# A change to a kernel

A Trainium2 kernel in Tile. Each change is traced through the code before it is run; then its result is given, and at the end why.

## The inputs

From the reference program:

~~~python
D_MODEL = 1024
BATCH = 1
SEQ = 1024
DEPTH = 1
CHUNK = 64
D_MIX = D_MODEL
CONV_WIDTH = D_MIX // 2
CONV_GROUPS = 8
CONV_K = 3
HGRN_WIDTH = D_MIX - CONV_WIDTH
HGRN_HEADS = 4
HGRN_DK = HGRN_WIDTH // HGRN_HEADS
HGRN_DV = HGRN_WIDTH // HGRN_HEADS
N_PROJ_SLOTS = 7
PROJ_WIDTH = 3 * CONV_WIDTH + 4 * HGRN_WIDTH
MEM_LEN = 256
XATTN_HEADS = 4
XATTN_HEAD_DIM = D_MODEL // XATTN_HEADS
N_GROUPS = 4
EXPERTS_PER_GROUP = 4
N_EXPERTS = N_GROUPS * EXPERTS_PER_GROUP
TOPK_IN_GROUP = 2
D_EXPERT = D_MODEL // 2
EPS = 1e-6
kernel_name = "hymba_conv_hgrn2_xattn_hiermoe_block"
_drawn_inputs = setup_inputs
def setup_inputs(seed: int = 0) -> dict:
    key = jax.random.key(seed)
    ks = jax.random.split(key, 24)
    f32 = jnp.float32
    def nrm(k, shape, scale):
        return jax.random.normal(k, shape, f32) * scale
    def gain(k, shape):
        return 1.0 + 0.02 * jax.random.normal(k, shape, f32)
    return {
        "x": jax.random.normal(ks[0], (BATCH, SEQ, D_MODEL), f32),
        "mem": jax.random.normal(ks[1], (BATCH, MEM_LEN, D_MODEL), f32),
        "mix_norm": gain(ks[2], (DEPTH, D_MODEL)),
        "w_in": nrm(ks[3], (DEPTH, D_MODEL, PROJ_WIDTH), D_MODEL ** -0.5),
        "conv_w": nrm(ks[4], (DEPTH, CONV_K, CONV_WIDTH), CONV_K ** -0.5),
        "hgrn_lb": jax.random.normal(ks[5], (DEPTH + 1, HGRN_WIDTH), f32),
        "hgrn_norm": gain(ks[6], (DEPTH, HGRN_WIDTH)),
        "w_out": nrm(ks[7], (DEPTH, D_MIX, D_MODEL), D_MIX ** -0.5),
        "xattn_norm": gain(ks[8], (DEPTH, D_MODEL)),
        "mem_norm": gain(ks[9], (DEPTH, D_MODEL)),
        "w_q": nrm(ks[10], (DEPTH, D_MODEL, D_MODEL), D_MODEL ** -0.5),
        "w_kv": nrm(ks[11], (DEPTH, D_MODEL, 2 * D_MODEL), D_MODEL ** -0.5),
        "w_o": nrm(ks[12], (DEPTH, D_MODEL, D_MODEL), D_MODEL ** -0.5),
        "ffn_norm": gain(ks[13], (DEPTH, D_MODEL)),
        "w_group": nrm(ks[14], (DEPTH, D_MODEL, N_GROUPS), D_MODEL ** -0.5),
        "b_group": nrm(ks[15], (DEPTH, N_GROUPS), 0.01),
        "w_expert": nrm(ks[16], (DEPTH, D_MODEL, N_EXPERTS), D_MODEL ** -0.5),
        "b_expert": nrm(ks[17], (DEPTH, N_EXPERTS), 0.01),
        "w_gate": nrm(ks[18], (DEPTH, N_EXPERTS, D_MODEL, D_EXPERT), D_MODEL ** -0.5),
        "w_up": nrm(ks[19], (DEPTH, N_EXPERTS, D_MODEL, D_EXPERT), D_MODEL ** -0.5),
        "w_down": nrm(ks[20], (DEPTH, N_EXPERTS, D_EXPERT, D_MODEL), D_EXPERT ** -0.5),
        "final_norm": gain(ks[21], (D_MODEL,)),
    }
def setup_inputs(seed=0):
    import zlib
    import numpy as np
    out = dict(_drawn_inputs(seed))
    spreads = {}
    factors = {'hgrn_norm': 3.512,
     'xattn_norm': 7.599,
     'mem_norm': 8.0,
     'ffn_norm': 2.733,
     'b_group': 64.0,
     'b_expert': 24.082,
     'final_norm': 7.539}
    for name, (base, spread) in spreads.items():
        noise = np.random.default_rng([zlib.crc32(name.encode()), seed]).standard_normal(out[name].shape)
        drawn = base * np.exp(spread * noise) if base else spread * noise
        out[name] = __import__('jax').numpy.asarray(drawn.astype(out[name].dtype))
    for name, factor in factors.items():
        out[name] = (out[name] * factor).astype(out[name].dtype)
    return out
~~~

## The kernel

This version passes the check below. Parts that the changes do not touch are left out, as marked.

~~~python
from collections import deque
from contextlib import ExitStack
import concourse.bass as bass
import concourse.tile as tile
from concourse import mybir
from concourse._compat import with_exitstack
F32 = mybir.dt.float32
F32R = mybir.dt.float32r
BF16 = mybir.dt.bfloat16
I32 = mybir.dt.int32
U32 = mybir.dt.uint32
U8 = mybir.dt.uint8
AF = mybir.ActivationFunctionType
ALU = mybir.AluOpType
AX = mybir.AxisListType
PE = mybir.EngineType.PE
ACT = mybir.EngineType.Activation
DVE = mybir.EngineType.DVE
PSUM = bass.MemoryType.PSUM
POOL = mybir.EngineType.Pool
DRAM = bass.MemoryType.DRAM
P = 128
T = 1024
D = 1024
NT = T // P
ND = D // P
HALF = 512
M = 256
NH = 4
NE = 16
DE = 512
EPS = 1e-6
N_SLOTS = 48
STEP = 1.5 * 2.0 ** 30
RAW = 8
ORDER = [4 * g + j for j in range(4) for g in range(4)]
LEVELS = (1, 2, 4, 8, 16, 32, 64)
ALIGNED = 16
NM = 4
V_MIX, V_XAT, V_MEM, V_FFN, V_CONV, V_LB, V_HN = 0, 8, 16, 24, 32, 44, 52
V_N = 56
C_BASE = 3 * P
C_PCOL = C_BASE + NE
C_BLANK = C_PCOL + NT
C_BIAS = C_BLANK + 1
C_NEVER = C_BIAS + 24
C_WR = C_NEVER + NT * 8
C_N = C_WR + ND * 24
MODES = "ABABABAB"
START = 12
FILL = 2
LAG = 2
class Slots:
    def __init__(self, pool, prefix, n, shape):
        self.pool, self.prefix, self.shape = pool, prefix, list(shape)
        self.free = deque(range(n))
        self.held = {}
    def get(self, dt=F32, shape=None):
        i = self.free.popleft()
        t = self.pool.tile(list(shape or self.shape), dt, tag=f"{self.prefix}{i}", bufs=1, name=f"{self.prefix}{i}")
        self.held[id(t)] = (i, t)
        return t
    def put(self, *tiles):
        for t in tiles:
            self.free.append(self.held.pop(id(t))[0])
    def left(self):
        return len(self.free)
@with_exitstack
def block_kernel(ctx: ExitStack, tc: tile.TileContext, A):
    nc = tc.nc
    act, dve, pool, pe, sp = nc.scalar, nc.vector, nc.gpsimd, nc.tensor, nc.sync
    HS = [slice(0, HALF), slice(HALF, T)]
    cut = lambda i: slice(i * P, (i + 1) * P)
    const = ctx.enter_context(tc.tile_pool(name="const", bufs=1))
    small = ctx.enter_context(tc.tile_pool(name="small", bufs=2))
    slots = Slots(ctx.enter_context(tc.tile_pool(name="slots", bufs=1)), "s", N_SLOTS, (P, T))
    banks = Slots(ctx.enter_context(tc.tile_pool(name="banks", bufs=1, space=PSUM)), "b", 8, (P, HALF))
    half = Slots(ctx.enter_context(tc.tile_pool(name="half", bufs=1)), "h", 3, (P, HALF))
    dram = ctx.enter_context(tc.tile_pool(name="dram", bufs=1, space=DRAM))
    now = [0.0]
    sides = []
    def spent(ns):
        now[0] += ns
    def side(gen, wait=0.0):
        s = [now[0] + wait, gen]
        sides.append(s)
        return s
    def step(s):
        try:
            gap = next(s[1])
            s[0] = now[0] + gap
            return True
        except StopIteration:
            sides.remove(s)
            return False
    def advance(ns):
        spent(ns)
        for s in list(sides):
            if s in sides and now[0] >= s[0]:
                step(s)
    def finish(s):
        while s in sides:
            step(s)
    ident = const.tile([P, P], F32, name="ident")
    vecs = const.tile([P, V_N], F32, name="vecs")
    ones = const.tile([P, P], F32, name="ones")
    warm = const.tile([P, 1], F32, name="warm")
    mhalf = const.tile([P, 8], F32, name="mhalf")
    tri_b = const.tile([P, P], BF16, name="tri_b")
    ones_b = const.tile([P, P], BF16, name="ones_b")
    base_b = const.tile([P, NE], BF16, name="base_b")
# ... lines 112 to 116 left out
    def busy(ps, n, after=None):
        for i in range(n):
            pe.matmul(ps[:, i % 2 * M:(i % 2 + 1) * M], ones_b if after is None else after, ones.bitcast(BF16),
                      start=True, stop=True)
    NX = T + P
    y_dram = dram.tile([8, P, T], F32, name="y_dram")
    h3d = dram.tile([NX, D], F32, name="h3d")
    acd = dram.tile([NX, D], F32, name="acd")
    def split_hi(hi, src, scale=None):
        if scale is None:
            act.copy(hi, src)
        else:
            act.activation(hi, src, AF.Copy, scale=scale)
    def split_lo(hi, lo, src, scale=None, eng=None):
        if scale is None:
            (eng or dve).tensor_tensor(lo, src, hi.bitcast(F32), op=ALU.subtract)
        else:
            dve.scalar_tensor_tensor(lo, src, scale, hi.bitcast(F32), op0=ALU.mult, op1=ALU.subtract)
    def split(hi, lo, src, scale=None):
        split_hi(hi, src, scale)
        split_lo(hi, lo, src, scale)
    def rstd_cols(out, ss, n):
        w = ss.shape[1]
        pool.tensor_scalar(out, ss, 1.0 / n, EPS, op0=ALU.mult, op1=ALU.add)
        pool.tensor_tensor(out, out, mhalf[:, 0:w], op=ALU.pow)
    class Stream:
        def __init__(self):
            self.jobs, self.flying, self.ready, self.half = deque(), deque(), {}, None
            self.limit, self.reserve, self.clock, self.depth, self.whole = 3, 0, 0.0, 2, False
            self.n, self.pooled, self.raw = 0, (), None
        def add(self, key, src, scale=None):
            self.jobs.append((key, src, scale))
        def load(self):
            while self.jobs and len(self.flying) < self.depth and (self.raw or self.raw is None and slots.left() > self.reserve):
                key, src, scale = self.jobs.popleft()
                w = slots.get() if self.raw is None else self.raw.popleft()
                sp.dma_start(w, src)
                self.clock = max(self.clock, now[0] + 2000.0) + 1500.0
                self.flying.append((key, w, scale, self.clock))
        def high(self):
            key, w, scale, _ = self.flying.popleft()
            hi, lo = slots.get(F32R), slots.get(F32R)
            split_hi(hi, w, scale)
            self.half = (key, w, scale, hi, lo)
        def low(self):
            key, w, scale, hi, lo = self.half
            self.half = None
            self.n += 1
            split_lo(hi, lo, w, scale, pool if self.n % 12 in self.pooled else dve)
            self.spare(w)
            self.ready[key] = (hi, lo)
            self.load()
        def spare(self, *ws):
            if self.raw is None:
                slots.put(*ws)
            else:
                self.raw.extend(ws)
        def run(self):
            while True:
                self.load()
                if self.half:
                    self.low()
                    yield 0.0
                elif (self.flying and (self.whole or now[0] >= self.flying[0][3]) and len(self.ready) < self.limit
                        and slots.left() >= 2 + self.reserve):
                    self.high()
                    if self.whole:
                        self.low()
                        yield 0.0
                    else:
                        yield 1200.0
                else:
                    yield 0.0
        def get(self, key):
            while key not in self.ready:
                self.load()
                if not self.half:
                    self.high()
                self.low()
            return self.ready[key]
        def drop(self, key):
            slots.put(*self.ready.pop(key))
    W = Stream()
    side(W.run())
    def products(ps, lh, ll, rh, rl, first, last):
        pe.matmul(ps, lh, rh, start=first, stop=False)
        pe.matmul(ps, lh, rl, start=False, stop=False)
        pe.matmul(ps, ll, rh, start=False, stop=last)
    def transposes(src, half):
        pt = banks.get()
        for c in range(4):
            pe.transpose(pt[:, cut(c)], src[:, cut(half * 4 + c)], ident)
        spent(440)
        return pt
    CB, CC, CX, HQ, HF, HI, HG = 0, 4, 8, 12, 16, 20, 24
    SEQ = [CC, CX, CB]
# ... lines 213 to 217 left out
    def load_x(k):
        xr = slots.get()
        for hs in HS:
            sp.dma_start(xr[:, hs], A["xT"][:, k, hs])
        xh[k], xl[k] = slots.get(F32R), slots.get(F32R)
        return xr
    def split_x(k, xr):
        for hs in HS:
            split(xh[k][:, hs], xl[k][:, hs], xr[:, hs], vecs[:, V_MIX + k:V_MIX + k + 1])
        slots.put(xr)
# ... lines 228 to 233 left out
    def load_w0(c):
        for i in SEQ[:2]:
            sp.dma_start(w0[i][0][:, c], A["w_in"][i][:, c])
    def split_w0(c):
        for i in SEQ[:2]:
            w, hi, lo = w0[i]
            split(hi[:, c], lo[:, c], w[:, c])
# ... lines 241 to 268 left out
    ssx = const.tile([P, NT], F32, name="ssx")
    rx = const.tile([P, NT], F32, name="rx")
    rbc = slots.get()
    lb = const.tile([P, 4], F32, name="lb")
    oml = const.tile([P, 4], F32, name="oml")
# ... lines 274 to 277 left out
    def begin():
        mx = small.tile([P, 4], F32, name="mx")
        e0 = small.tile([P, 4], F32, name="e0")
        e1 = small.tile([P, 4], F32, name="e1")
# ... lines 282 to 323 left out
    def proj_mm(ps, i, k, hf):
        wh, wl = W.ready[("in", i)]
        products(ps, wh[:, cut(k)], wl[:, cut(k)], xh[k][:, HS[hf]], xl[k][:, HS[hf]], k == 0, k == ND - 1)
# ... lines 327 to 350 left out
        cw = lambda tap: vecs[:, V_CONV + tap * 4 + j:V_CONV + tap * 4 + j + 1]
# ... lines 352 to 381 left out
        def gates():
            act.activation(f, z, AF.Sigmoid)
            yield 1300.0
            act.activation(k, z, AF.Sigmoid, scale=-1.0)
            slots.put(z)
            dve.tensor_scalar(f, f, oml[:, c], lb[:, c], op0=ALU.mult, op1=ALU.add)
            yield 1300.0
            dve.tensor_scalar(k, k, oml[:, c], None, op0=ALU.mult)
# ... lines 390 to 395 left out
        def silu():
            act.activation(sg, gg, AF.Sigmoid)
            yield 1300.0
            dve.tensor_tensor(gg, gg, sg, op=ALU.mult)
            slots.put(sg)
# ... lines 401 to 405 left out
    def hgrn(h, f, k, q, vt, gg):
# ... lines 407 to 430 left out
        for li, w in enumerate(LEVELS):
# ... lines 432 to 435 left out
            for c in range(NT):
# ... lines 437 to 439 left out
                else:
                    for b in range(64 // w):
                        n, p = c * 64 // w + b, 2 * b * w
                        pe.matmul(pl[p:p + w, c * w:(c + 1) * w], k4[:, n, 0, :], q4[:, n, 1, :], start=True, stop=True)
            spent(1712 if w < ALIGNED else 880)
            tv = tot[:, 0:2 * nb].rearrange("p (n two) -> p n two", two=2)
            dve.tensor_tensor(k4[:, :, 0, :], k4[:, :, 0, :], tv[:, :, 1:2].to_broadcast([P, nb, w]), op=ALU.mult)
            dve.tensor_tensor(q4[:, :, 1, :], q4[:, :, 1, :], tv[:, :, 0:1].to_broadcast([P, nb, w]), op=ALU.mult)
            nt_ = slots.get(F32, (P, HALF))
            dve.tensor_tensor(nt_[:, 0:nb], tv[:, :, 0], tv[:, :, 1], op=ALU.mult)
            if w < ALIGNED:
                dve.copy_predicated(sc.rearrange("p (n w) -> p n w", w=2 * w)[:, :, w:2 * w],
                                    masks[:, li * HALF:(li + 1) * HALF].rearrange("p (n w) -> p n w", w=w),
                                    pl.rearrange("p (n w) -> p n w", w=w))
            else:
                for p in range(0, P, 2 * w):
                    act.copy(sc[p:p + w].rearrange("p (c t) -> p c t", t=P)[:, :, p + w:p + 2 * w],
# ... lines 457 to 462 left out
        for hf in range(2):
            pt = transposes(k, hf)
            act.copy(kn[:, HS[hf]], pt)
            banks.put(pt)
            yield 1300.0
        slots.put(k)
        S = slots.get()
        for hf in range(2):
            pv = banks.get()
            for c in range(4 - hf):
                cs = cut(hf * 4 + c)
                pe.matmul(pv[:, cut(c)], kn[:, cs], vn[:, cs], start=True, stop=True)
            spent(880)
            for c in range(4 - hf):
                i = hf * 4 + c
                if i == 0:
                    dve.tensor_copy(S[:, cut(0)], pv[:, cut(0)])
                else:
                    dve.scalar_tensor_tensor(S[:, cut(i)], S[:, cut(i - 1)], tot[:, i:i + 1], pv[:, cut(c)],
                                             op0=ALU.mult, op1=ALU.add)
# ... lines 483 to 487 left out
        sso = small.tile([P, NT], F32, tag="sso", name="sso")
        ro = small.tile([P, NT], F32, tag="ro", name="ro")
        po = []
        for hf in range(2):
            po.append(banks.get())
            for c in range(4):
                i = hf * 4 + c
                pe.matmul(po[hf][:, cut(c)], sc[:, cut(i)], vn[:, cut(i)], start=True, stop=(i == 0))
                if i > 0:
                    pe.matmul(po[hf][:, cut(c)], q[:, cut(i)], S[:, cut(i - 1)], start=False, stop=True)
            spent(1750)
            for c in range(4):
# ... lines 500 to 512 left out
        for hf in range(2):
            pt = transposes(on, hf)
            dve.scalar_tensor_tensor(y[:, HS[hf]], pt, vecs[:, V_HN + h:V_HN + h + 1], gg[:, HS[hf]],
                                     op0=ALU.mult, op1=ALU.mult)
            banks.put(pt)
            yield 1300.0
        slots.put(on, gg)
# ... lines 520 to 526 left out
    for h in range(4):
        st = hgrn_inputs(h)
        if hs_ is not None:
            finish(hs_)
        hs_ = side(hgrn(h, *st))
# ... lines 532 to 544 left out
    for e in range(8):
        W.add(("o", e), A["w_o"][e])
    for s, e in enumerate(ORDER):
        for k in range(ND):
            W.add(("gu", e, k), A["w_gu"][e, k])
        if s > 0:
            for k in range(4):
                W.add(("dn", ORDER[s - 1], k), A["w_dn"][ORDER[s - 1], k])
    for k in range(4):
        W.add(("dn", ORDER[-1], k), A["w_dn"][ORDER[-1], k])
    mt = []
    def memory():
        ms = [slots.get() for _ in range(2)]
        mr = [slots.get() for _ in range(2)]
        ssm = small.tile([P, 2], F32, name="ssm")
        rm = small.tile([P, 2], F32, name="rm")
        rmb = const.tile([P, M], F32, name="rmb")
        dg = const.tile([P, M], F32, name="dg")
# ... lines 563 to 572 left out
        for i in range(2):
            dve.tensor_scalar(dg[:, cut(i)], ident, rm[:, i:i + 1], None, op0=ALU.mult)
        yield 1300.0
        pr = banks.get()
        pe.matmul(pr[:, 0:M], ones, dg, start=True, stop=True)
        spent(430)
        act.copy(rmb, pr[:, 0:M])
        banks.put(pr)
        yield 1300.0
        for i in range(2):
# ... lines 583 to 585 left out
            for k in range(4):
                ks = slice(k * M, (k + 1) * M)
                split(hi[:, ks], lo[:, ks], mr[i][:, ks], vecs[:, V_MEM + 4 * i + k:V_MEM + 4 * i + k + 1])
                yield 400.0
            slots.put(mr[i])
# ... lines 591 to 600 left out
    def kv_part(i, e, lo):
        key = (i, e // 4, lo)
        if key not in kvt:
            kvt[key] = slots.get(F32R)
        return kvt[key][:, (e % 4) * M:(e % 4 + 1) * M]
    for i in range(16):
# ... lines 607 to 610 left out
        ps = banks.get()
# ... lines 612 to 615 left out
        W.drop(("kv", i))
        split(kv_part(i // 8, i % 8, 0), kv_part(i // 8, i % 8, 1), ps[:, 0:M])
        banks.put(ps)
    for m_ in mt:
# ... lines 620 to 622 left out
    ss2 = const.tile([P, NT], F32, name="ss2")
    r2 = const.tile([P, NT], F32, name="r2")
# ... lines 625 to 627 left out
    def transposed(src, out, kill=False):
        hi, lo = slots.get(F32R), slots.get(F32R)
        out.append((hi, lo))
        for hf in range(2):
            pt = transposes(src, hf)
            if hf == 1 and kill:
                slots.put(src)
            split_hi(hi[:, HS[hf]], pt)
            yield 600.0
            split_lo(hi[:, HS[hf]], lo[:, HS[hf]], pt)
            banks.put(pt)
            yield 600.0
    xts = deque()
# ... lines 641 to 670 left out
    for h in range(NH):
        wq = [W.get(("q", h * 2 + i)) for i in range(2)]
        for d in range(ND):
# ... lines 674 to 679 left out
            hs = slice(h * M, (h + 1) * M)
            split(kh[d][:, hs], kl[d][:, hs], ps[:, 0:M], vecs[:, V_XAT + d:V_XAT + d + 1])
            banks.put(ps)
        W.drop(("q", h * 2))
# ... lines 684 to 688 left out
    def rows_times(x, wh, wl, then):
        hi, lo = x
        for n in range(2):
            ps = banks.get()
            for k in range(8):
                products(ps, hi[:, cut(k)], lo[:, cut(k)], wh[k][:, HS[n]], wl[k][:, HS[n]], k == 0, k == 7)
                advance(648)
            then(n, ps)
            banks.put(ps)
        slots.put(hi, lo)
    prob = []
    def softmax(t):
        r = r2[:, t:t + 1]
        mx = small.tile([P, 4], F32, tag="smx", name="mx")
        sm = small.tile([P, 4], F32, tag="ssm_", name="sm")
        pb = slots.get()
        prob.append(pb)
        def then(n, ps):
            m2 = mx[:, 2 * n:2 * n + 2]
            dve.tensor_reduce(m2, ps.rearrange("p (h m) -> p h m", h=2), axis=AX.X, op=ALU.max)
            dve.tensor_scalar(m2, m2, r, -1.0, op0=ALU.mult, op1=ALU.mult)
            for h in range(2 * n, 2 * n + 2):
                act.activation(pb[:, h * M:(h + 1) * M], ps[:, (h % 2) * M:(h % 2 + 1) * M], AF.Exp,
                               scale=r, bias=mx[:, h:h + 1], accum_out=sm[:, h:h + 1])
            s2 = sm[:, 2 * n:2 * n + 2]
            dve.reciprocal(s2, s2)
            for h in range(2 * n, 2 * n + 2):
                dve.tensor_scalar(pb[:, h * M:(h + 1) * M], pb[:, h * M:(h + 1) * M], sm[:, h:h + 1], None,
                                  op0=ALU.mult)
        return then
    W.limit = 1
    for t in range(NT):
        W.reserve = NT - len(prob) + 2
        x = xts.popleft()
        if t + 1 < NT:
            s = side(transposed(x1[t + 1], xts), 1500.0)
        else:
            s = side(transposed(prob[0], xts, kill=True), 1500.0)
        rows_times(x, kh, kl, softmax(t))
        finish(s)
# ... lines 729 to 732 left out
    for h in range(NH):
        W.reserve = 18 - 4 * h
        wo = [W.get(("o", h * 2 + i)) for i in range(2)]
        for mt_ in range(2):
            j = h * 2 + mt_
            vh[j], vl[j] = slots.get(F32R), slots.get(F32R)
            for n in range(2):
                ps = banks.get()
                for i in range(2):
                    e = h * 2 + i
                    products(ps, kv_part(1, e, 0)[:, cut(mt_)], kv_part(1, e, 1)[:, cut(mt_)],
                             wo[i][0][:, HS[n]], wo[i][1][:, HS[n]], i == 0, i == 1)
                    advance(648)
                split(vh[j][:, HS[n]], vl[j][:, HS[n]], ps)
                banks.put(ps)
        W.drop(("o", h * 2))
        W.drop(("o", h * 2 + 1))
    for key in list(kvt):
        slots.put(kvt.pop(key))
    fnorm = slots.get()
    pool.dma_start(fnorm, A["ffn_norm"])
    two = const.tile([P, NE], I32, name="two")
    more = const.tile([P, 1], I32, name="more")
    idf = const.tile([P, P], F32, name="idf")
    idi = const.tile([P, P], I32, name="idi")
    wts = const.tile([P, P], F32, name="wts")
    pid, pwt = banks.get(), banks.get()
    sel = []
    def route(t, x2, gap):
        tt = lambda name, shape, dt=F32: small.tile([P] + list(shape), dt, tag="rt_" + name, bufs=2, name=name)
        ss = tt("ss", [2])
        r3 = tt("r3", [1])
        h3, xT, jk = slots.get(), slots.get(), slots.get(F32, (P, HALF))
        def logits(ks):
            for k in ks:
                pe.matmul(pl[:, 0:24], xT[:, cut(k)], wr[:, k, :], start=(k == 0), stop=(k == ND - 1))
            spent(215 * len(ks))
        for n in range(2):
            pt = transposes(x2, n)
            act.copy(xT[:, HS[n]], pt)
            banks.put(pt)
            act.activation(jk, x2[:, HS[n]], AF.Square, accum_out=ss[:, n:n + 1])
            if n == 0:
# ... lines 776 to 784 left out
        if t == NT - 1:
            logits(range(4, ND))
        else:
            yield gap
            logits(range(ND))
        slots.put(xT)
        lg = tt("lg", [24])
        dve.scalar_tensor_tensor(lg, pl[:, 0:24], r3, br, op0=ALU.mult, op1=ALU.add)
        banks.put(pl)
        def largest(name, v):
            m, i = tt("m" + name, [8]), tt("i" + name, [8], U32)
            dve.max(m, v)
            dve.max_index(i, m, v)
            return m, i
        mg, ig = largest("g", lg[:, 0:8])
        ohg = tt("ohg", [4])
        ig_ = ig[:, 0:1]
        dve.tensor_tensor(ohg, iota[:, 0:4], ig_.to_broadcast([P, 4]), op=ALU.is_equal)
        act.activation(h3[:, HS[1]], x2[:, HS[1]], AF.Copy, scale=r3)
        pool.tensor_tensor(h3[:, HS[1]], h3[:, HS[1]], fnorm[:, HS[1]], op=ALU.mult)
        act.activation(h3[:, HS[0]], h3[:, HS[0]], AF.Copy, scale=r3)
        pool.dma_start(h3d[cut(t), :], h3)
        slots.put(h3)
        yield gap
        yield gap
        pk = tt("pk", [4, 4])
        dve.tensor_tensor(pk, lg[:, 8:24].rearrange("p (g j) -> p j g", j=4),
                          ohg[:, None, :].to_broadcast([P, 4, 4]), op=ALU.mult)
        el = never[:, t]
        dve.tensor_reduce(el[:, 0:4], pk, axis=AX.X, op=ALU.add)
        me, ie = largest("e", el)
        oh = tt("oh", [2, 4])
        dve.tensor_tensor(oh, iota[:, None, 0:4].to_broadcast([P, 2, 4]),
                          ie[:, 0:2, None].to_broadcast([P, 2, 4]), op=ALU.is_equal)
        O = const.tile([P, 2, 4, 4], BF16, name=f"sel{t}")
# ... lines 820 to 823 left out
        pk_ = banks.get()
        pe.matmul(pk_[:, 0:NE], ones_b, base_b, start=True, stop=False)
        for u in range(t):
            for j in range(2):
                pe.matmul(pk_[:, 0:NE], ones_b, sel[u][:, j], start=False, stop=False)
        for j in range(2):
            pe.matmul(pk_[:, 0:NE], tri_b, sel[t][:, j], start=False, stop=(j == 1))
        spent(60 * t)
        rk = tt("rk", [2, NE])
        dve.tensor_tensor(rk, sel[t], pk_[:, None, 0:NE].to_broadcast([P, 2, NE]), op=ALU.mult)
        banks.put(pk_)
        rr, up, lo, row = (tt(n, [2]) for n in ("rr", "up", "lo", "row"))
        dve.tensor_reduce(rr, rk, axis=AX.X, op=ALU.add)
        dve.tensor_scalar(up, rr, 0.5 - P / 2, STEP, op0=ALU.add, op1=ALU.add)
        dve.scalar_tensor_tensor(lo, up, STEP, rr, op0=ALU.subtract, op1=ALU.subtract)
        dve.tensor_scalar(up, up, STEP, None, op0=ALU.subtract)
        dve.tensor_scalar(row, lo, pcol[:, t:t + 1], None, op0=ALU.add)
        yield gap
        ov = slots.get(F32R, (P, 2, 4, P))
        for j in range(2):
            dve.tensor_scalar(ov[:, j, 0], iota, lo[:, j:j + 1], 0.0, op0=ALU.add, op1=ALU.is_equal)
            dve.tensor_scalar(ov[:, j, 1], steps, up[:, j:j + 1], row[:, j:j + 1], op0=ALU.is_equal, op1=ALU.mult)
        yield gap
        for j in range(2):
            pe.matmul(pid[:, 0:P], ov[:, j, 0], ov[:, j, 1], start=(t == 0 and j == 0),
                      stop=(t == NT - 1 and j == 1))
        spent(220)
        if t == NT - 1:
            dve.tensor_scalar(idi, pid[:, 0:P], blank, None, op0=ALU.add)
            pc = banks.get()
            for u in range(NT):
                for j in range(2):
                    pe.matmul(pc[:, 0:NE], ones_b, sel[u][:, j], start=(u + j == 0), stop=(u + j == NT))
            cf = tt("cf", [NE])
            mc = tt("mc", [1])
            dve.tensor_reduce(mc, pc[:, 0:NE], axis=AX.X, op=ALU.max)
            dve.tensor_scalar(more, mc, float(2 * P), None, op0=ALU.is_gt)
            dve.tensor_scalar(cf, pc[:, 0:NE], float(P), None, op0=ALU.is_gt)
            dve.tensor_copy(two, cf)
            banks.put(pc)
            dve.tensor_scalar(idf, pid[:, 0:P], blank, None, op0=ALU.add)
        yield gap
        pool.dma_start(acd[cut(t), :], x2)
        slots.put(x2)
        ng, n1, sg, x2_, dn = (tt(n, [1]) for n in ("ng", "n1", "sg", "x2", "dn"))
        eg = tt("eg", [4])
        w2, wh, wl = tt("w2", [2]), tt("wh", [2], F32R), tt("wl", [2], F32R)
        dve.tensor_scalar(ng, mg[:, 0:1], -1.0, None, op0=ALU.mult)
        dve.tensor_scalar(n1, me[:, 0:1], -1.0, None, op0=ALU.mult)
        act.activation(eg, lg[:, 0:4], AF.Exp, bias=ng, accum_out=sg)
        act.activation(x2_, me[:, 1:2], AF.Exp, bias=n1)
        dve.tensor_scalar(dn, x2_, 1.0, sg, op0=ALU.add, op1=ALU.mult)
        dve.reciprocal(w2[:, 0:1], dn)
        dve.tensor_tensor(w2[:, 1:2], w2[:, 0:1], x2_, op=ALU.mult)
        split(wh, wl, w2)
        yield gap
        for j in range(2):
            for a, w in enumerate((wh, wl)):
                dve.tensor_scalar(ov[:, j, 2 + a], steps, up[:, j:j + 1], w[:, j:j + 1].bitcast(F32),
                                  op0=ALU.is_equal, op1=ALU.mult)
        yield gap
        for j in range(2):
            pe.matmul(pwt[:, 0:2 * P], ov[:, j, 0], ov[:, j, 2:4], start=(t == 0 and j == 0),
                      stop=(t == NT - 1 and j == 1))
        slots.put(ov)
# ... lines 889 to 893 left out
    for t in range(NT):
        x = xts.popleft()
        s = side(transposed(prob[t + 1], xts, kill=True), 1500.0) if t + 1 < NT else None
        def then(n, ps, t=t):
            dve.tensor_tensor(x1[t][:, HS[n]], ps, x1[t][:, HS[n]], op=ALU.add)
            if t == NT - 1 and n == 0:
                rl.append(route(t, x1[t], 0.0))
                next(rl[0])
        rows_times(x, vh, vl, then)
        if s is not None:
            finish(s)
        if t + 1 < NT:
            rs.append(side(route(t, x1[t], 1500.0), 1300.0))
        if len(rs) > 2 or t == NT - 2:
            finish(rs.popleft())
    for r in rs:
        finish(r)
    slots.put(*vh, *vl)
    stop_w, W.limit = W.limit, 0
    finish(side(rl[0]))
    banks.put(pid, pwt)
    slots.put(fnorm, cst)
    W.limit, W.reserve, W.depth = 0, 0, 4
    def slot(e, i):
        return idi[:, e * 8 + i:e * 8 + i + 1], wts[:, e * 8 + i:e * 8 + i + 1]
    xg = [slots.get() for _ in range(2)]
    og = [slots.get() for _ in range(2)]
    x0_bufs = deque([slots.get(F32R) for _ in range(2)] for _ in range(2))
    x1_buf = [slots.get(F32R) for _ in range(2)]
    hid = [slots.get(F32R) for _ in range(2)]
    gu_banks = [banks.get() for _ in range(4)]
    dn_banks = [banks.get() for _ in range(2)]
    for t in xg:
        pool.memset(t, 0.0)
    def gather(ix, i):
        rows = bass.IndirectOffsetOnAxis(ap=ix, axis=0)
        pool.indirect_dma_start(out=xg[i], out_offset=None, in_=h3d, in_offset=rows,
                                bounds_check=T - 1, oob_is_err=False)
    def turned(i, x):
        ops = []
        for h in range(2):
            pt = banks.get()
            for c in range(4):
                pe.transpose(pt[:, cut(c)], xg[i][:, cut(4 * h + c)], ident)
            ops += [lambda h=h, pt=pt: split_hi(x[0][:, HS[h]], pt),
                    lambda h=h, pt=pt: split_lo(x[0][:, HS[h]], x[1][:, HS[h]], pt)]
            banks.put(pt)
        return ops
    def gate_up(i, x, w, k):
        xh, xl = (x_[:, cut(k)] for x_ in x)
        wh, wl = w
        for lh, r, first, last in ((xh, wh, k == 0, False), (xh, wl, False, False), (xl, wh, False, k == ND - 1)):
            for n in range(2):
                pe.matmul(gu_banks[2 * i + n], lh, r[:, HS[n]], start=first, stop=last)
    def hidden(i):
        act.activation(hrow[i], gu_banks[2 * i], AF.Silu)
        dve.tensor_tensor(hrow[i], hrow[i], gu_banks[2 * i + 1], op=ALU.mult)
    def over(i):
        pt = banks.get()
        for c in range(4):
            pe.transpose(pt[:, cut(c)], hrow[i][:, cut(c)], ident)
        split_hi(hid[i][:, HS[0]], pt)
        split_lo(hid[i][:, HS[0]], hid[i][:, HS[1]], pt)
        banks.put(pt)
    def down(i, w, k):
        hh, hl = hid[i][:, cut(k)], hid[i][:, cut(4 + k)]
        wh, wl = w
        for lh, r, first, last in ((hh, wh, k == 0, False), (hh, wl, False, False), (hl, wh, False, k == 3)):
            for n in range(2):
                pe.matmul(dn_banks[n], lh, r[:, HS[n]], start=first, stop=last)
    def weighted(i, wcol):
        for n in range(2):
            act.activation(og[i][:, HS[n]], dn_banks[n], AF.Copy, scale=wcol)
    def add_rows(i, ix):
        rows = bass.IndirectOffsetOnAxis(ap=ix, axis=0)
        pool.indirect_dma_start(out=acd, in_=og[i], in_offset=None, compute_op=ALU.add, out_offset=rows)
    def run(ops):
        for f in ops:
            f()
    def second(e, work, ps):
        with tc.If(flags[e] > 0, preferred_fallthrough_block=True):
            work()
    hrow = [half.get() for _ in range(2)]
    routed = half.get(BF16, (P, P))
    act.copy(routed, idf)
    act.activation(warm, routed[:, 0:1], AF.Silu)
    for b in gu_banks:
        busy(b, 2 * FILL, routed)
    half.put(routed)
    def others():
        vm = nc.values_load(more[0:1, 0:1], min_val=0, max_val=1)
        with tc.If(vm > 0):
            with tc.For_i(0, NE, 1) as e:
                def weights(name, k):
                    hi, lo = slots.get(F32R), slots.get(F32R)
                    w = slots.get()
                    sp.dma_start(w, A[name][bass.ds(e, 1), k].rearrange("o p f -> (o p) f"))
                    split(hi, lo, w)
                    slots.put(w, hi, lo)
                    return hi, lo
                with tc.For_i(2, NT, 2) as t:
                    ix, wc = [], []
                    xs = [x0_bufs[0], x1_buf]
                    for i in range(2):
                        ix.append(small.tile([P, 1], I32, tag=f"ix{i}", name="ix"))
                        wc.append(small.tile([P, 1], F32, tag=f"wc{i}", name="wc"))
                        dve.tensor_copy(ix[i], idi[:, bass.ds(e * 8 + t + i, 1)])
                        dve.tensor_copy(wc[i], wts[:, bass.ds(e * 8 + t + i, 1)])
                        gather(ix[i], i)
                        run(turned(i, xs[i]))
                    for k in range(ND):
                        w = weights("w_gu", k)
                        for i in range(2):
                            gate_up(i, xs[i], w, k)
                    for i in range(2):
                        hidden(i)
                        over(i)
                    for i in range(2):
                        for k in range(4):
                            down(i, weights("w_dn", k), k)
                        weighted(i, wc[i])
                        add_rows(i, ix[i])
    def fetch(e, i):
        gather(slot(e, i)[0], i)
    for i in range(2):
        fetch(ORDER[0], i)
    others()
    for i in range(2):
        fetch(ORDER[0], i)
    class Weights:
        def __init__(self, jobs, flying, ready, n_raw):
            self.jobs, self.ready = jobs, ready
            self.flying = deque((key, w) for key, w, _, _ in flying)
            self.raw = deque()
            self.want = n_raw - len(self.flying)
            self.pair = deque()
            while self.want:
                self.raw.append(slots.free.popleft())
                self.want -= 1
            while slots.free:
                self.pair.append(slots.free.popleft())
        def place(self, free, dt):
            i = free.popleft()
            t = slots.pool.tile(list(slots.shape), dt, tag=f"s{i}", bufs=1, name=f"s{i}")
            slots.held[id(t)] = (i, t)
            return t
        def put(self, free, *tiles):
            for t in tiles:
                free.append(slots.held.pop(id(t))[0])
        def load(self):
            while self.jobs and self.raw:
                key, src, _ = self.jobs.popleft()
                w = self.place(self.raw, F32)
                sp.dma_start(w, src)
                self.flying.append((key, w))
        def split(self, n):
            while n > 0 and self.flying and len(self.pair) >= 2:
                key, w = self.flying.popleft()
                hi, lo = self.place(self.pair, F32R), self.place(self.pair, F32R)
                split(hi, lo, w)
                self.put(self.raw, w)
                self.ready[key] = (hi, lo)
                self.load()
                n -= 1
        def get(self, key):
            while key not in self.ready:
                assert self.flying and len(self.pair) >= 2, key
                self.split(1)
            return self.ready[key]
        def drop(self, key):
            self.put(self.pair, *self.ready.pop(key))
    with tc.manual_schedule():
        flags = [pe.value_load(two[0:1, e:e + 1], min_val=0, max_val=1) for e in range(NE)]
        X = Weights(W.jobs, W.flying, W.ready, RAW)
        X.load()
        x0 = x0_bufs[0]
        for i, x in enumerate((x0, x1_buf)):
            run(turned(i, x))
        for i in range(2):
            fetch(ORDER[1], i)
        for s, e in enumerate(ORDER):
            p = ORDER[s - 1] if s else None
            nx = ORDER[s + 1] if s + 1 < NE else None
            for k in range(ND):
                gate_up(0, x0, X.get(("gu", e, k)), k)
                X.split(1)
            hidden(0)
            ws = [X.get(("gu", e, k)) for k in range(ND)]
            def more_rows():
                for k in range(ND):
                    gate_up(1, x1_buf, ws[k], k)
            second(e, more_rows, gu_banks[2])
            for k in range(ND):
                X.drop(("gu", e, k))
            if nx is not None:
                x0 = x0_bufs[(s + 1) % 2]
                ops = turned(0, x0)
                if s + 2 < NE:
                    fetch(ORDER[s + 2], 0)
                run(ops)
            X.split(2)
            hidden(1)
            if p is not None:
                wd = [X.get(("dn", p, k)) for k in range(4)]
                for k in range(4):
                    down(0, wd[k], k)
                X.split(1)
                weighted(0, slot(p, 0)[1])
                add_rows(0, slot(p, 0)[0])
            if nx is not None:
                ops = turned(1, x1_buf)
                if s + 2 < NE:
                    fetch(ORDER[s + 2], 1)
                run(ops)
            over(0)
            X.split(2)
            if p is not None:
                def more_down():
                    for k in range(4):
                        down(1, wd[k], k)
                second(p, more_down, dn_banks[0])
                weighted(1, slot(p, 1)[1])
                add_rows(1, slot(p, 1)[0])
                for k in range(4):
                    X.drop(("dn", p, k))
            over(1)
        LAST = ORDER[-1]
        wd = [X.get(("dn", LAST, k)) for k in range(4)]
        def more_down():
            for k in range(4):
                down(1, wd[k], k)
        second(LAST, more_down, dn_banks[0])
        weighted(1, slot(LAST, 1)[1])
        add_rows(1, slot(LAST, 1)[0])
        for k in range(4):
            down(0, wd[k], k)
    for k in range(4):
        X.drop(("dn", LAST, k))
    slots.free.extend((*X.raw, *X.pair))
    slots.put(*xg, og[0], *x0_bufs[0], *x0_bufs[1], *x1_buf, *hid)
    banks.put(*gu_banks)
    acc = [slots.get() for _ in range(NT)]
    for t in range(NT):
        sp.dma_start(acc[t], acd[cut(t), :])
    row, fn, oh = slots.get(), slots.get(), slots.get(F32R)
    pool.iota(row, pattern=[[1, T]], base=0, channel_multiplier=0, allow_small_or_imprecise_dtypes=True)
    pool.dma_start(fn, A["final_norm"])
    dve.tensor_scalar(oh, row, idf[:, LAST * 8:LAST * 8 + 1], None, op0=ALU.is_equal)
    og = slots.get(F32R), slots.get(F32R)
    for n in range(2):
        split(og[0][:, HS[n]], og[1][:, HS[n]], dn_banks[n], slot(LAST, 0)[1])
    banks.put(*dn_banks)
    ssf = const.tile([P, 2 * NT], F32, name="ssf")
    rf = const.tile([P, NT], F32, name="rf")
    pss, jk = {}, {}
    def placed(t):
        jk[t] = slots.get()
        pss[t] = [banks.get() for _ in range(2)]
        for n, ps in enumerate(pss[t]):
            for i in range(2):
                pe.matmul(ps, oh[:, cut(t)], og[i][:, HS[n]], start=(i == 0), stop=(i == 1 and MODES[t] != "B"))
            if MODES[t] == "B":
                pe.matmul(ps, ident, acc[t][:, HS[n]], start=False, stop=True)
    def added(t):
        if MODES[t] != "B":
            for n, ps in enumerate(pss[t]):
                dve.tensor_tensor(acc[t][:, HS[n]], ps, acc[t][:, HS[n]], op=ALU.add)
    def summed(t):
        r, s2 = rf[:, t:t + 1], [ssf[:, 2 * t + n:2 * t + n + 1] for n in range(2)]
        if MODES[t] == "B":
            for n, ps in enumerate(pss[t]):
                act.activation(jk[t][:, HS[n]], ps, AF.Square, scale=1.0 / 32.0, accum_out=s2[n])
            pool.tensor_scalar(r, s2[0], s2[1], EPS, op0=ALU.add, op1=ALU.add)
        else:
            act.activation(jk[t], acc[t], AF.Square, scale=1.0 / 32.0, accum_out=s2[0])
            pool.tensor_scalar(r, s2[0], EPS, None, op0=ALU.add)
        pool.tensor_tensor(r, r, mhalf[:, 0:1], op=ALU.pow)
        slots.put(jk[t])
    def scaled(t):
        r = rf[:, t:t + 1]
        if MODES[t] == "A":
            dve.scalar_tensor_tensor(acc[t], acc[t], r, fn, op0=ALU.mult, op1=ALU.mult)
        elif MODES[t] == "B":
            for n, ps in enumerate(pss[t]):
                dve.scalar_tensor_tensor(acc[t][:, HS[n]], ps, r, fn[:, HS[n]], op0=ALU.mult, op1=ALU.mult)
        else:
            act.activation(acc[t], acc[t], AF.Copy, scale=r)
            pool.tensor_tensor(acc[t], acc[t], fn, op=ALU.mult)
        banks.put(*pss[t])
        sp.dma_start(A["out"][cut(t), :], acc[t])
    with tc.manual_schedule():
        for t in range(NT + LAG):
            if t < NT:
# ... lines 1187 to 1191 left out
def layout(inputs):
    import numpy as np
    I = {k: np.asarray(v) for k, v in inputs.items()}
# ... lines 1195 to 1197 left out
    A = {"x": c(x), "xT": c(x.T.reshape(ND, P, T).transpose(1, 0, 2))}
    cols = lambda v: np.asarray(v).reshape(-1, P).T
    A["vecs"] = c(np.concatenate([
        cols(I["mix_norm"][0]), cols(I["xattn_norm"][0]), cols(I["mem_norm"][0]), cols(I["ffn_norm"][0]),
        cols(I["conv_w"][0].reshape(-1)), cols(I["hgrn_lb"].reshape(-1)), cols(I["hgrn_norm"][0])], axis=1))
    A["w_in"] = c(I["w_in"][0].reshape(ND, P, 28, P).transpose(2, 1, 0, 3).reshape(28, P, T))
    A["mem"] = c(I["mem"][0])
# ... lines 1205 to 1208 left out
    A["w_o"] = c(I["w_o"][0].reshape(8, P, D))
    gu = [I[n][0].reshape(NE, ND, P, DE) for n in ("w_gate", "w_up")]
    A["w_gu"] = c(np.concatenate(gu, axis=3))
    A["ffn_norm"] = c(np.broadcast_to(I["ffn_norm"][0][None], (P, D)))
    A["w_dn"] = c(I["w_down"][0].reshape(NE, 4, P, D))
    A["final_norm"] = c(np.broadcast_to(I["final_norm"][None], (P, D)))
    rows = lambda v: np.broadcast_to(np.asarray(v, f), (P, len(v)))
    first = np.zeros((P, NE), f)
    first[0] = np.arange(NE) * T
    wr = np.concatenate([I["w_group"][0], np.zeros((D, 4), f), I["w_expert"][0]], axis=1)
    never = f(-3.0e38)
    A["cst"] = c(np.concatenate([
        np.triu(np.ones((P, P), f), 1), rows(np.arange(P)), rows(np.arange(P) * P), first,
        np.arange(P, dtype=f)[:, None] + np.arange(NT, dtype=f) * P - T,
        np.arange(T, T + P, dtype=f)[:, None],
        rows(np.concatenate([I["b_group"][0], np.full(4, never), I["b_expert"][0]])),
        np.full((P, NT * 8), never), wr.reshape(ND, P, 24).transpose(1, 0, 2).reshape(P, ND * 24)], axis=1))
    A["ident"] = np.eye(P, dtype=f)
    mk = np.zeros((P, NM, 64), f)
    for li, w in enumerate(LEVELS[:NM]):
        for j in range(64):
            b0 = (j // w) * 2 * w
# ... lines 1231 to 1233 left out
def kernel(**inputs):
# ... lines 1235 to 1239 left out
    A = {}
    feed = {}
    for name, a in arrays.items():
        feed[f"in_{name}_dram"] = a
        A[name] = nc.dram_tensor(f"in_{name}_dram", a.shape, mybir.dt.from_np(a.dtype), kind="ExternalInput").ap()
    A["out"] = nc.dram_tensor("out_0_dram", (T, D), F32, kind="ExternalOutput").ap()
    with tile.TileContext(nc) as tc:
        block_kernel(tc, A)
    r = run_bass_kernel_spmd(nc, [feed], core_ids=[0])
    return np.asarray(r.results[0]["out_0_dram"]).reshape(1, T, D)
~~~

## The check

Each version is built for the chip and then run in the instruction-level simulator with its race detector on. The run must end, and the outputs must be finite and agree with the reference within bounds. A version can fail by a data race, a semaphore race, a deadlock, NaN or inf, wrong values, a read of memory that it has not written, or a refusal by the build. The simulator fills memory that was never written with NaN and refuses most reads of bytes that still belong to an earlier tile. Tile gives a tile its slot at its first write; tiles of one tag take their slots in the order in which the code first writes them, while other ready work may be reordered; a deadlock over slots is found when the kernel is built.

## Change 1, to the kernel above

~~~diff
--- before.py
+++ after.py
@@ -751,7 +751,10 @@
         slots.put(kvt.pop(key))
     fnorm = slots.get()
     pool.dma_start(fnorm, A["ffn_norm"])
-    two = const.tile([P, NE], I32, name="two")
+    two = const.tile([P, 1], I32, name="two")
+    bits = const.tile([P, NE], F32, name="bits")
+    for e in range(NE):
+        pool.memset(bits[:, e:e + 1], 2.0 ** e)
     more = const.tile([P, 1], I32, name="more")
     idf = const.tile([P, P], F32, name="idf")
     idi = const.tile([P, P], I32, name="idi")
@@ -855,11 +858,13 @@
                 for j in range(2):
                     pe.matmul(pc[:, 0:NE], ones_b, sel[u][:, j], start=(u + j == 0), stop=(u + j == NT))
             cf = tt("cf", [NE])
+            cw = tt("cw", [1])
             mc = tt("mc", [1])
             dve.tensor_reduce(mc, pc[:, 0:NE], axis=AX.X, op=ALU.max)
             dve.tensor_scalar(more, mc, float(2 * P), None, op0=ALU.is_gt)
-            dve.tensor_scalar(cf, pc[:, 0:NE], float(P), None, op0=ALU.is_gt)
-            dve.tensor_copy(two, cf)
+            dve.scalar_tensor_tensor(cf, pc[:, 0:NE], float(P), bits, op0=ALU.is_gt, op1=ALU.mult)
+            dve.tensor_reduce(cw, cf, axis=AX.X, op=ALU.add)
+            dve.tensor_copy(two, cw)
             banks.put(pc)
             dve.tensor_scalar(idf, pid[:, 0:P], blank, None, op0=ALU.add)
         yield gap
@@ -923,21 +928,25 @@
     hid = [slots.get(F32R) for _ in range(2)]
     gu_banks = [banks.get() for _ in range(4)]
     dn_banks = [banks.get() for _ in range(2)]
+    out_banks = dn_banks, gu_banks[2:4]
     for t in xg:
         pool.memset(t, 0.0)
     def gather(ix, i):
         rows = bass.IndirectOffsetOnAxis(ap=ix, axis=0)
         pool.indirect_dma_start(out=xg[i], out_offset=None, in_=h3d, in_offset=rows,
                                 bounds_check=T - 1, oob_is_err=False)
-    def turned(i, x):
+    def turned(i, x, e=None):
+        pts = [banks.get() for _ in range(2)]
+        def turn():
+            for h, pt in enumerate(pts):
+                for c in range(4):
+                    pe.transpose(pt[:, cut(c)], xg[i][:, cut(4 * h + c)], ident)
+        second(e, turn) if i else turn()
         ops = []
-        for h in range(2):
-            pt = banks.get()
-            for c in range(4):
-                pe.transpose(pt[:, cut(c)], xg[i][:, cut(4 * h + c)], ident)
+        for h, pt in enumerate(pts):
             ops += [lambda h=h, pt=pt: split_hi(x[0][:, HS[h]], pt),
                     lambda h=h, pt=pt: split_lo(x[0][:, HS[h]], x[1][:, HS[h]], pt)]
-            banks.put(pt)
+        banks.put(*pts)
         return ops
     def gate_up(i, x, w, k):
         xh, xl = (x_[:, cut(k)] for x_ in x)
@@ -948,10 +957,12 @@
     def hidden(i):
         act.activation(hrow[i], gu_banks[2 * i], AF.Silu)
         dve.tensor_tensor(hrow[i], hrow[i], gu_banks[2 * i + 1], op=ALU.mult)
-    def over(i):
+    def over(i, e=None):
         pt = banks.get()
-        for c in range(4):
-            pe.transpose(pt[:, cut(c)], hrow[i][:, cut(c)], ident)
+        def turn():
+            for c in range(4):
+                pe.transpose(pt[:, cut(c)], hrow[i][:, cut(c)], ident)
+        second(e, turn) if i else turn()
         split_hi(hid[i][:, HS[0]], pt)
         split_lo(hid[i][:, HS[0]], hid[i][:, HS[1]], pt)
         banks.put(pt)
@@ -960,19 +971,22 @@
         wh, wl = w
         for lh, r, first, last in ((hh, wh, k == 0, False), (hh, wl, False, False), (hl, wh, False, k == 3)):
             for n in range(2):
-                pe.matmul(dn_banks[n], lh, r[:, HS[n]], start=first, stop=last)
+                pe.matmul(out_banks[i][n], lh, r[:, HS[n]], start=first, stop=last)
     def weighted(i, wcol):
         for n in range(2):
-            act.activation(og[i][:, HS[n]], dn_banks[n], AF.Copy, scale=wcol)
+            act.activation(og[i][:, HS[n]], out_banks[i][n], AF.Copy, scale=wcol)
     def add_rows(i, ix):
         rows = bass.IndirectOffsetOnAxis(ap=ix, axis=0)
         pool.indirect_dma_start(out=acd, in_=og[i], in_offset=None, compute_op=ALU.add, out_offset=rows)
     def run(ops):
         for f in ops:
             f()
-    def second(e, work, ps):
-        with tc.If(flags[e] > 0, preferred_fallthrough_block=True):
+    def second(e, work):
+        if e is None:
             work()
+        if e is not None:
+            with tc.If((flags & (1 << e)) > 0, preferred_fallthrough_block=True):
+                work()
     hrow = [half.get() for _ in range(2)]
     routed = half.get(BF16, (P, P))
     act.copy(routed, idf)
@@ -1063,12 +1077,12 @@
         def drop(self, key):
             self.put(self.pair, *self.ready.pop(key))
     with tc.manual_schedule():
-        flags = [pe.value_load(two[0:1, e:e + 1], min_val=0, max_val=1) for e in range(NE)]
+        flags = pe.value_load(two[0:1, 0:1], min_val=0, max_val=(1 << NE) - 1)
         X = Weights(W.jobs, W.flying, W.ready, RAW)
         X.load()
         x0 = x0_bufs[0]
         for i, x in enumerate((x0, x1_buf)):
-            run(turned(i, x))
+            run(turned(i, x, ORDER[0]))
         for i in range(2):
             fetch(ORDER[1], i)
         for s, e in enumerate(ORDER):
@@ -1082,7 +1096,7 @@
             def more_rows():
                 for k in range(ND):
                     gate_up(1, x1_buf, ws[k], k)
-            second(e, more_rows, gu_banks[2])
+            second(e, more_rows)
             for k in range(ND):
                 X.drop(("gu", e, k))
             if nx is not None:
@@ -1100,29 +1114,30 @@
                 X.split(1)
                 weighted(0, slot(p, 0)[1])
                 add_rows(0, slot(p, 0)[0])
-            if nx is not None:
-                ops = turned(1, x1_buf)
-                if s + 2 < NE:
-                    fetch(ORDER[s + 2], 1)
-                run(ops)
             over(0)
-            X.split(2)
+            X.split(1)
             if p is not None:
                 def more_down():
                     for k in range(4):
                         down(1, wd[k], k)
-                second(p, more_down, dn_banks[0])
+                second(p, more_down)
                 weighted(1, slot(p, 1)[1])
                 add_rows(1, slot(p, 1)[0])
                 for k in range(4):
                     X.drop(("dn", p, k))
-            over(1)
+            over(1, e)
+            X.split(1)
+            if nx is not None:
+                ops = turned(1, x1_buf, nx)
+                if s + 2 < NE:
+                    fetch(ORDER[s + 2], 1)
+                run(ops)
         LAST = ORDER[-1]
         wd = [X.get(("dn", LAST, k)) for k in range(4)]
         def more_down():
             for k in range(4):
                 down(1, wd[k], k)
-        second(LAST, more_down, dn_banks[0])
+        second(LAST, more_down)
         weighted(1, slot(LAST, 1)[1])
         add_rows(1, slot(LAST, 1)[0])
         for k in range(4):
~~~

### Trace

1. Hunks in order.
- H1: `two` becomes [P,1] I32; new const `bits` [P,16] F32, 16 Pool memsets of 2^e.
- H2: `cf` = (count > 128) * bits; new tag `rt_cw`; reduce-add into `cw`; copy to `two`.
- H3: `out_banks = dn_banks, gu_banks[2:4]`; `turned` takes both PSUM tiles first, and for i = 1 its transposes go through `second`.
- H4: `over(1, e)` transposes go through `second`.
- H5: `down` and `weighted` use `out_banks[i]`; `second` tests a bit of one register and runs unconditionally when e is None.
- H6: one `value_load` of `two`; the prologue `turned` gets `ORDER[0]`.
- H7: argument dropped from `second(e, more_rows)`.
- H8: `turned(1, x1_buf, nx)` and its fetch move to the end of the trip; `X.split(2)` becomes two `X.split(1)`.

2. H1, H2. Is the mask exact and legal? `cw` is a sum of distinct powers 2^0..2^15, at most 65535, below 2^24, so the fp32 sum and the copy to I32 are exact, and `max_val=(1 << NE) - 1` holds. `scalar_tensor_tensor(cf, pc[:, 0:NE], float(P), bits, ...)` has one PSUM tensor input and one SBUF input. The memsets write all 16 columns of `bits` in SBUF before `route` is traced. With 2048 token-expert pairs over 16 experts the mean count is 128, so unless all counts equal 128, at least one expert has count below 128 and a clear bit. The skipped branch is therefore taken.

3. H3 bank count. After `banks.put(pid, pwt)`, `gu_banks` holds 4 and `dn_banks` 2, leaving 2 free; call them A and B. `pts = [banks.get() for _ in range(2)]` takes both and `banks.put(*pts)` returns both. `over` takes one. No `popleft` meets an empty deque.

4. H3, H5 aliasing. Does `down(1)` into `gu_banks[2:4]` destroy data that is still needed? In trip s: `gate_up(1)` for e writes `gu_banks[2]`, `[3]`; `hidden(1)` reads them into `hrow[1]`; later `more_down` for p overwrites them from `hid[1]`, which `over(1)` of trip s-1 wrote; `weighted(1)` reads them; `gate_up(1)` of trip s+1 restarts with `start=first`. They are the same tile objects, so write-after-read edges are tracked on them. In `others()`, `hidden(1)` precedes `down(1)` as well. For LAST, `down(0)` still writes `dn_banks`, which the final `split(og...)` reads. The aliasing holds.

5. Skipped `down(1)`: `weighted(1)` reads `gu_banks[2:4]`. `busy(b, 2 * FILL, routed)` makes 4 matmuls of 256 columns alternating halves, so all 512 columns of those tiles were written under their own names. The values are finite, and the unfilled slots have index `blank` (rows T..T+127 of `acd`), so they land outside the output rows. This read is covered by `busy`.

6. New moved write: `turned(1, x1_buf, e)`. Trace the prologue. `turned(0, x0, 0)` gets tiles on A and B, transposes into them, and `run` splits them into `x0`. Then `turned(1, x1_buf, ORDER[0])` calls `banks.get()` twice, which makes two new tiles via `self.pool.tile(..., tag=f"{self.prefix}{i}", bufs=1)` on A and B. Their only writers are the eight `pe.transpose` calls inside `with tc.If((flags & (1 << e)) > 0, ...)`. Their readers, `split_hi(x[0][:, HS[h]], pt)` on ACT and `split_lo(...)` on DVE, are in `ops` and run outside the If. When bit e is clear, no instruction writes these tiles, and ACT reads bank A, whose bytes were last written as the `turned(0)` tile. Is there any other writer under the new name? `busy` covers `gu_banks`, not `pts`; no memset touches `pts`. In the loop over `ORDER` the passing code wrote `pt` unconditionally, and its conditional writes through `second` went only to long-lived tiles with an unconditional earlier write. Here the bytes still belong to an earlier tile, which the check refuses.

7. Same question for `over(1, e)`. `pt = banks.get()` is a fresh tile. In trip 0 the free deque after `turned(0)` is [A, B]; `over(0)` takes A and returns it, giving [B, A]; `over(1, 0)` takes B. With bit 0 clear, `split_hi(hid[1][:, HS[0]], pt)` reads B, last written by the `turned(0)` tile for h = 1. `turned(1, x1_buf, nx)` then takes A and B, tested on bit nx. Over the prologue and trips 0..14, `turned(1)` is tested for ORDER[0]..ORDER[15], and trips 0..15 test `over(1, e)`; every expert is visited. By step 2 some bit is clear, so the stale read is reached on every schedule, at the first expert in ORDER (0, 4, 8, 12, 1, ...) whose count is at most 128.

8. Could NaN come instead? A and B have been written many times with finite fp32 data in all 512 columns by transposes, so stale bytes would be finite. On the chip the garbage would only reach the blank rows. The failure is the ownership refusal, not a NaN.

9. Slots. Each new tile gets its slot at its first write, traced inside the If. The previous tile of that tag is released after its readers: in the prologue the `run` of `turned(0)` precedes it in program order; in a trip `over(0)` and `over(1)` split their tiles before `turned(1)` is traced. No cycle appears in the printed order. How the builder treats a slot taken inside an If block, and `flags & (1 << e)` on a register value, the Trainium skill does not say.

10. H8 ordering. `turned(1, x1_buf, nx)` writes `x1_buf` after `gate_up(1)` of trip s read it and before trip s+1 needs it. `fetch(ORDER[s + 2], 1)` follows the transposes that read `xg[1]`: in trip 0 they read the ORDER[1] rows fetched in the prologue, in trip 14 the ORDER[15] rows fetched in trip 13, and trip 15 skips. `X.get` splits on demand, and the split budget per trip is unchanged (2+1+1+1 beside the eight in the k loop); the second `X.split(1)` now comes after the `dn` drops, with more pairs free. In `others()` e is None, so every transpose there is unconditional.

11. The omitted lines of `route` (the `sel` construction among them) are not relied on beyond two selections per token.

12. Weighing. The mask, bank count, aliasing and reorder close. One fault is certain whenever an expert has at most 128 tokens, which the counting in step 2 makes near certain: the unconditional `split_hi` reads a fresh PSUM tile whose only writes sit in a skipped If. A build refusal over the in-If allocation or the bit test is possible but not shown by printed lines. The expected first failure is the simulator refusing a read of a bank that still holds an earlier tile's data.

Verdict before the run: it reads memory that it has not written, or goes out of bounds (chance of passing: 14 in 100).

### Result

The version failed with a data race.

~~~text
PsumBankConflict: PSUM bank conflict (core 0): Activation READ(b6_7528) and the earlier DVE READ(b6_7499) both use PSUM bank 6, partitions 0-31, and nothing orders them: the earlier instruction is DVE instruction #839 and engine Activation is only synchronized with DVE instructions through #838.
Prior Instruction I-7505 : DVE TensorTensor wait:S[Activation_49]>=524 out=[dt.float32r@s42_6871_set+512:[[1024, 128], [1, 512]]] in=[dt.float32@b6_7499_set:[[512, 128], [1, 512]], dt.float32@s42_6871_set:[[1024, 128], [1, 512]]] op=AluOpType.subtract  update:S[DVE_49]++1
Current Instruction I-7544 : ACT TensorCopy wait:S[PE_49]>=4463 out=[dt.float32r@s1_6869_set:[[1024, 128], [1, 512]]] in=[dt.float32@b6_7528_set:[[512, 128], [1, 512]]]  update:S[Activation_49]++1
~~~

## Trying a fix

Activation's read of `b6_7528` has no order after DVE #839's read of `b6_7499` in bank 6. In trip 0, `over(0)` takes that bank and its `split_lo` is the DVE read; `over(1, e)` takes the other bank; `turned(1, x1_buf, nx)` gets the first one again, and its `split_hi` is the Activation read. The wait for the old tile's release belongs to the new tile's first write, which `second(e, turn) if i else turn()` put in the skipped If. Activation waits only for PE. A repair needs an unconditional PE write before each such If. `over` has the same slip. So likely has `gu_banks[3]`: DVE reads it in `hidden(1)`, `down(1)` may be skipped, Activation reads it in `weighted(1)`. `busy` supplies defined bytes and keeps the transposes conditional.

~~~diff
--- before.py
+++ after.py
@@ -942,4 +942,7 @@
                 for c in range(4):
                     pe.transpose(pt[:, cut(c)], xg[i][:, cut(4 * h + c)], ident)
+        if i and e is not None:
+            for pt in pts:
+                busy(pt, 2)
         second(e, turn) if i else turn()
         ops = []
@@ -963,4 +966,6 @@
             for c in range(4):
                 pe.transpose(pt[:, cut(c)], hrow[i][:, cut(c)], ident)
+        if i and e is not None:
+            busy(pt, 2)
         second(e, turn) if i else turn()
         split_hi(hid[i][:, HS[0]], pt)
@@ -1121,4 +1126,5 @@
                     for k in range(4):
                         down(1, wd[k], k)
+                busy(gu_banks[3], 2)
                 second(p, more_down)
                 weighted(1, slot(p, 1)[1])
@@ -1138,4 +1144,5 @@
             for k in range(4):
                 down(1, wd[k], k)
+        busy(gu_banks[3], 2)
         second(LAST, more_down)
         weighted(1, slot(LAST, 1)[1])
~~~

Each fresh tile now has its first write outside the If, so PE waits for the earlier readers on either path and Activation's wait for PE carries that order. Two 256-column matmuls cover all 512 columns with finite values. `gu_banks[3]` is rewritten only after `hidden(1)` has used it. No slot or bank is added. The remaining risk is another dependency carried solely by skipped PE work, such as one on `xg[1]` or `hrow[1]`; this is less likely than a pass. Chance of passing: 77 in 100.

The patched version passed the check.

The run confirms that the patch cures the reported conflict (not run on a chip). It keeps both sets of transposes conditional and gives up two `busy` matmuls per bank, which run on the taken path too. The `gu_banks[3]` hunks were not tested alone, so that second conflict is not proven. "A repair needs an unconditional PE write" is too strong: there, reading the bank on DVE in `weighted(1)` would also order the reads. No further place shows.

## Why change 1 failed

The rule is in the Trainium skill, "PSUM — Partial Sum Buffer": two engines may not access one bank and quadrant together, reads included. Before the change the unconditional transposes stood between the two reads: PE waited for DVE to leave the bank, and ACT waited for PE.

A chip would be harmed if the reads overlap: that page reports status 1004 and wrong data for colliding readers, here real rows of `over(0)` (timing not run).

The trace in hindsight. The forecast was wrong. Steps 6 and 7 found the right place and counted the banks correctly, but asked only who writes the bytes. Step 9 stopped short: "in a trip `over(0)` and `over(1)` split their tiles before `turned(1)` is traced" is true of the traced order, but the step took that order for ordering between engines and did not list the waits that vanish with the skipped block.

Step 8 is false in "On the chip the garbage would only reach the blank rows": a collision can also spoil the DVE read of `over(0)`, which holds real rows. Steps 4 and 5 left a question unasked: with `more_down` skipped, `weighted(1)` reads `gu_banks[3]` on ACT after `hidden(1)` read it on DVE. The `busy` of the prologue supplies data, not this order, and no run shows whether another wait gives it. In the patched version a `busy` placed between the two reads supplies both. Steps 6, 8 and 12 named the ownership refusal as the failure without weighing the bank conflict on the same read.

To carry over. When a change moves all PE writes to a PSUM bank into a `tc.If` while the readers stay outside, trace the skipped path: name the bank's last reader and next reader, and if they are on different engines, find an unconditional instruction that still orders them.
